# A change to a kernel

A Trainium2 kernel in raw Bass. Each change is traced through the code before it is run; then its result is given, and at the end why.

## The inputs

From the reference program:

~~~python
D_MODEL = 1024
BATCH = 1
SEQ = 128
DEPTH = 2
DEC_BATCH = 1
DEC_SEQ = 256
PAST_LEN = 128
GRID_W = 64
N_EVEN = (DEPTH + 1) // 2
N_ODD = DEPTH // 2
EPS = 1e-6
Q_BLOCK = 128
ROPE_THETA = 10000.0
SSD_HEADS = 16
SSD_HEADDIM = 64
SSD_INNER = SSD_HEADS * SSD_HEADDIM
SSD_GROUPS = 2
SSD_STATE = 64
SSD_CONV = 3
SSD_CHUNK = 128
SSD_CONV_DIM = SSD_INNER + 2 * SSD_GROUPS * SSD_STATE
MLA_HEADS = 8
MLA_Q_LORA = 256
MLA_KV_LORA = 128
MLA_NOPE = 64
MLA_ROPE = 32
MLA_V = 64
MLA_QK = MLA_NOPE + MLA_ROPE
EVEN_SPLITS = (SSD_INNER,
               SSD_INNER + SSD_CONV_DIM,
               SSD_INNER + SSD_CONV_DIM + SSD_HEADS,
               SSD_INNER + SSD_CONV_DIM + SSD_HEADS + MLA_Q_LORA)
E_IN = EVEN_SPLITS[-1] + MLA_KV_LORA + MLA_ROPE
E_OUT = SSD_INNER + MLA_HEADS * MLA_V
GQA_HEADS = 16
GQA_KV_HEADS = 4
GQA_HEAD_DIM = 64
ODD_SPLITS = (GQA_HEADS * GQA_HEAD_DIM, (GQA_HEADS + GQA_KV_HEADS) * GQA_HEAD_DIM)
O_OUT = GQA_HEADS * GQA_HEAD_DIM
TOP_K = 2
~~~

The reference program's inputs, by name, type and shape:

~~~text
x_prompt: float32 [1, 128, 1024]
x_sample: float32 [1, 256, 1024]
c: float32 [1, 1024]
state_ssd_fwd: float32 [1, 1, 16, 64, 64]
state_ssd_bwd: float32 [1, 1, 16, 64, 64]
cache_mla_ckv: float32 [1, 1, 128, 128]
cache_mla_kpe: float32 [1, 1, 128, 32]
cache_gqa_k: float32 [1, 1, 128, 4, 64]
cache_gqa_v: float32 [1, 1, 128, 4, 64]
c_ctx: float32 [1024]
g_mix: float32 [2, 1024]
g_ffn: float32 [2, 1024]
w_ada: float32 [2, 1024, 6144]
b_ada: float32 [2, 6144]
w_router: float32 [1024, 16]
router_bias: float32 [16]
w_exp_gate: float32 [2, 16, 1024, 256]
w_exp_up: float32 [2, 16, 1024, 256]
w_exp_down: float32 [2, 16, 256, 1024]
w_in_even: float32 [1, 1024, 2736]
ssd_conv_w: float32 [1, 3, 1280]
ssd_conv_b: float32 [1, 1280]
ssd_a_log_fwd: float32 [1, 16]
ssd_a_log_bwd: float32 [1, 16]
ssd_dt_bias_fwd: float32 [1, 16]
ssd_dt_bias_bwd: float32 [1, 16]
ssd_d: float32 [1, 16]
ssd_norm: float32 [1, 1024]
mla_q_a_norm: float32 [1, 256]
mla_w_q_b: float32 [1, 256, 768]
mla_kv_a_norm: float32 [1, 128]
mla_w_kv_b: float32 [1, 128, 1024]
mla_q_norm: float32 [1, 96]
mla_k_norm: float32 [1, 96]
w_out_even: float32 [1, 1536, 1024]
w_in_odd: float32 [1, 1024, 1536]
gqa_q_norm: float32 [1, 64]
gqa_k_norm: float32 [1, 64]
w_out_odd: float32 [1, 1024, 1024]
~~~

## The kernel

This version passes the check below. Parts that the changes do not touch are left out, as marked.

~~~python
import math
from contextlib import ExitStack
import numpy as np
import concourse.bass as bass
from concourse import mybir
P = 128
D = 1024
DC = D // P
T = 384
NT = T // P
DEPTH = 2
EPS = 1e-6
HS, PS, NS = 16, 64, 64
HG = HS // 2
HM, NOPE, ROPE, VM = 8, 64, 32, 64
QM = NOPE + ROPE
HQ, HKV, HD = 16, 4, 64
# ... lines 18 to 20 left out
CONV_C = 10
SLOT = 3072
RING = 8
N_ADA, N_INE, N_OUTE, N_MOE, N_INO, N_OUTO = 16, 7, 4, 32, 4, 3
# ... lines 25 to 47 left out
def build(nc, small_d, x_d, w_d, y_d, stf_d, stb_d, ckv_d, kpe_d, gk_d, gv_d):
# ... lines 49 to 51 left out
    AX = mybir.AxisListType
    MUL, ADD, SUB, MAX, MIN, EQ = ALU.mult, ALU.add, ALU.subtract, ALU.max, ALU.min, ALU.is_equal
    ctx = ExitStack()
    with ctx:
        sb = lambda name, n: ctx.enter_context(nc.sbuf_tensor(name, [P, n], f32))
        sem = lambda name: ctx.enter_context(nc.semaphore(name))
# ... lines 58 to 62 left out
        U_SIZE = 15110
        U = sb("U", U_SIZE)
        ps = ctx.enter_context(nc.psum_tensor("ps", [P, 8, 512], f32))
# ... lines 66 to 69 left out
        ident, ones = sm("ident"), sm("ones")
        tri = [sm("tri_f"), sm("tri_b")]
        mask = [sm("mask_f"), sm("mask_b")]
        def region(base, *widths):
            out, at = [], base
            for w in widths:
                out.append(U[:, at:at + w])
                at += w
            assert at <= U_SIZE, at
            return out
        mod = [misc[:, 0:96], misc[:, 96:192]]
        condS = misc[:, 192:208]
        AB = misc[:, 208:240]
        ssd_r = misc[:, 240:241]
# ... lines 84 to 89 stand in the diff
        oTy3 = oTy.rearrange("p (c t) -> p c t", c=8)
        oTm3 = oTm.rearrange("p (c t) -> p c t", c=4)
        latT = lat.rearrange("p (c t) -> p c t", c=3)
# ... lines 93 to 96 left out
        dec = [oTm[:, 0:512], oTm[:, 512:1024]]
        xw = ytok = oTm[:, 0:1024]
        ytmp = oTm[:, 1024:1536]
# ... lines 100 to 122 stand in the diff
        xgT3 = xgT.rearrange("p (b n) -> p b n", b=NT)
        yacc3 = yacc.rearrange("p (b n) -> p b n", b=NT)
        rt48 = [rt[:, 48 * i:48 * i + 48] for i in range(12)]
# ... lines 126 to 135 left out
        names = """in_small in_x cond_ready ada_done mod_ready sq_ready ss_used r_ready h_ready ab_ready slot_used job_done
            free_act free_dve chain_dve chain_act xr_ready xr_used xc_raw xc_ready z_ready lat_copied
            dk_copied e_in e_mid dt_ready cum_copied e_cum
# ... lines 139 to 145 stand in the diff
        slot_full = [sem(f"slot_full{i}") for i in range(RING)]
        steps = "au_done sil_ready act_ready tr_done trc_ready dn_done acc_ready".split()
        MAIN = {n: sem(n) for n in steps}
        OVER = {n: sem("over_" + n) for n in steps}
        outs = {n: sem("stored_" + n) for n in ("y", "stf", "stb", "ckv", "kpe", "gk", "gv")}
        jobs = []
        def job(name, by):
# ... lines 153 to 168 stand in the diff
                job(("dk",), "D")
                for c in range(CONV_C):
# ... lines 171 to 226 left out
        index = {n: i for i, (n, _) in enumerate(jobs)}
        assert len(index) == len(jobs)
        emptied, _cnt = [], {"A": 0, "D": 0}
        for n, by in jobs:
            _cnt[by] += 1
# ... lines 232 to 237 stand in the diff
        TILE = [slice(P * t, P * t + P) for t in range(NT)]
        SEG = [slice(0, P), slice(P, T)]
        block = ctx.enter_context(nc.Block())
        @block.sync
        def _(sp):
            def load(n, at, wait):
                if wait is not None:
                    sp.wait_ge(S["slot_used"], wait)
# ... lines 246 to 253 left out
            sp.wait_ge(S["x_new"], 4 * DC)
            sp.dma_start(y_d, xT[:, :, :]).then_inc(outs["y"], 16)
            for n in outs:
                sp.wait_ge(outs[n], 16)
        @block.tensor
        def _(pe):
            at = [0]
            def fill(*name):
                j = at[0]
                assert jobs[j][0] == name, (jobs[j], name)
                if j >= RB:
                    by, n = emptied[j - RB]
                    pe.wait_ge(free_of[by], n)
                at[0] += 1
                return bank(j)
            def filled(ins):
                ins.then_inc(S["job_done"], 1)
            def slot(n):
                pe.wait_ge(slot_full[n % RING], 16 * (n // RING + 1))
                return ring[:, n % RING, :]
            def used(ins):
# ... lines 275 to 293 stand in the diff
                for k in range(DC):
                    ins = mm(b[:, 0:T], ones, hT[:, k, :], start=(k == 0), stop=(k == DC - 1))
                filled(ins)
            def project(name, out, lhs, rhs, n=DC):
# ... lines 298 to 347 stand in the diff
                        b = fill("out", l, sum(cols[:j]) + m)
                        ins = project("out", b[:, 0:T], lambda k: w[:, k, P * m:P * m + P], src, n_k)
                        filled(ins)
                    pe.drain().then_inc(S["slot_used"], 1)
            def moe(l):
# ... lines 353 to 372 left out
                for by in "AD":
                    pe.wait_ge(free_of[by], max([n for o, n in emptied[:at[0]] if o == by]))
# ... lines 375 to 377 left out
                with pe.Fori(0, NG) as g:
# ... lines 379 to 434 left out
                    for e in range(GS):
# ... lines 436 to 440 left out
                        if e:
                            down(e - 1, MAIN, (e - 1) % 2, 2, 4, GS, e - 1)
                            pe.drain().then_inc(S["slot_used"], 2)
# ... lines 444 to 455 left out
                    pe.drain().then_inc(S["slot_used"], 2)
# ... lines 457 to 473 left out
            for s in range(N_INE):
                w = slot(S_INE + s).rearrange("p (k n) -> p k n", k=DC)
                for m in range(3):
                    c = 3 * s + m
                    if c < 13:
                        b = fill("xbc", c) if c < CONV_C else fill("lat", c - CONV_C)
                        filled(project("in", b[:, 0:T], lambda k: w[:, k, P * m:P * m + P], lambda k: hT[:, k, :]))
                if s >= 4:
                    lo = P if s == 4 else 0
                    for t in range(NT):
# ... lines 484 to 490 stand in the diff
                ins = mm(b[:, 48 * d:48 * d + 48], tri[d], e96[3][:, 48 * d:48 * d + 48], start=True, stop=True)
            filled(ins)
            b = fill("tot")
            filled(mm(b[:, 0:96], ones, e96[3], start=True, stop=True))
            pe.wait_ge(S["xc_ready"], CONV_C)
            nfull = 0
            for i, (t, full) in enumerate(STEPS):
# ... lines 498 to 505 left out
                if full:
# ... lines 507 to 509 left out
                    base = 8 * nfull
# ... lines 511 to 517 left out
                    def diag(u):
                        q, d = u // 2, u % 2
                        pe.wait_ge(S["s_ready"], base + u + 1)
# ... lines 521 to 526 left out
                    cums(0)
                    for u in range(8):
# ... lines 529 to 537 stand in the diff
                            if d == 0:
                                pe.wait_ge(S["st_done"], 1 if t == 1 else 2)
# ... lines 540 to 549 left out
                for d in STATES[i]:
                    pe.wait_ge(S["xw_ready"], sum(len(x) for x in STATES[:i]) + STATES[i].index(d) + 1)
                    b = fill("st", i, d)
# ... lines 553 to 561 stand in the diff
                ins = mm(b[:, 0:T], ones, lsq[:, T * k:T * k + T], start=(k == 0), stop=(k == 1))
            filled(ins)
            b = fill("sl", 1)
# ... lines 565 to 578 left out
            for s in range(4):
                src = latT[:, 2, TILE[s]] if s < NT else sm("ckv_cache")
# ... lines 581 to 584 left out
                for hh in range(2):
                    b = fill("kT", s, hh)
                    for h in range(4):
                        ins = pe.transpose(b[0:QM, P * h:P * h + P], mkt[:, QM * (4 * hh + h):QM * (4 * hh + h) + QM], ident)
# ... lines 589 to 595 stand in the diff
            pe.wait_ge(S["h_ready"], 3)
            for s in range(N_INO):
# ... lines 598 to 601 left out
                pe.drain().then_inc(S["slot_used"], 1)
# ... lines 603 to 616 left out
            for c in range(4):
                ins = pe.transpose(b[:, P * c:P * c + P], gkt[:, P * c:P * c + P], ident)
            filled(ins)
            pe.wait_ge(S["qkT_ready"], 2 * (NT + 4) + 3 * NT + 1)
# ... lines 621 to 627 stand in the diff
        def _(act):
            n_chain, n_taken = [0], [0]
            mine = [j for j, (_, by) in enumerate(jobs) if by == "A"]
            def link(ins):
                n_chain[0] += 1
                ins.then_inc(S["chain_act"], 1)
                act.wait_ge(S["chain_act"], n_chain[0])
            def take(*name):
                j = mine[n_taken[0]]
                assert jobs[j][0] == name, (jobs[j], name)
                act.wait_ge(S["job_done"], j + 1)
                n_taken[0] += 1
                return bank(j)
            def emptied_by(ins):
                ins.then_inc(S["free_act"], 1)
            def after(name):
                act.wait_ge(S["job_done"], index[name] + 1)
            A = act.activation
# ... lines 646 to 651 left out
            A(condS, sm("cond"), ACT.Silu).then_inc(S["cond_ready"], 1)
            def norm(l, i):
                if l == 0 and i == 0:
                    act.wait_ge(S["in_x"], 16)
                else:
                    act.wait_ge(S["x_new"], DC * (2 * l + i))
                A(hT, xT[:, :, :], ACT.Square).then_inc(S["sq_ready"], 1)
                b = take("ss", l, i)
                link(A(rn, b[:, 0:T], ACT.Ln, bias=EPS, scale=1.0 / D))
# ... lines 661 to 689 stand in the diff
            def moe(l):
                norm(l, 1)
                b = take("rt", l)
                A(rt48[0], b[:, 0:48], ACT.Exp, scale=-1.0).then_inc(S["rt_exp"], 1)
                act.wait_ge(S["rt_exp"], l + 1)
                act.sem_inc(S["free_act"], 1)
                for n in ("gk", "gv") if l else ():
                    act.wait_ge(outs[n], 16)
# ... lines 698 to 701 left out
                with act.Fori(0, NG) as g:
                    def count(per_group, n):
                        return g * per_group + (per_group * NG * l + n)
                    def gather(b):
                        act.wait_ge(S["xg_done"], count(NT, b + 1))
                        act.copy(S_sb[:, T * b:T * b + T], ps[:, 3, 0:T])
                        act.copy(xg, ps[:, 4:6, :].rearrange("p a n -> p (a n)")).then_inc(S["xg_copied"], 1)
                        act.wait_ge(S["xgT_done"], count(NT, b + 1))
                        act.copy(xgT3[:, b, 512:1024], ps[:, 3, :]).then_inc(S["xgT_by_act"], 1)
                    def silu(M, at_, bank_, per, n):
                        act.wait_ge(M["au_done"], count(per, n + 1))
                        A(sil_of[at_], ps[:, bank_, 0:256], ACT.Silu).then_inc(M["sil_ready"], 1)
                    def turned_act(M, at_, bank_t, per, n):
                        act.wait_ge(M["tr_done"], count(per, n + 1))
                        act.copy(actT_of[at_], ps[:, bank_t, 0:256]).then_inc(M["trc_ready"], 1)
# ... lines 717 to 725 left out
                    for e in range(GS):
# ... lines 727 to 729 left out
                        for b in (1, 2):
# ... lines 731 to 734 left out
                            with act.Else():
                                for k in ("sil_ready", "trc_ready"):
                                    if n:
# ... lines 738 to 743 stand in the diff
                act.wait_ge(S["xc_raw"], c + 1)
                A(xc3[:, c, :], xc3[:, c, :], ACT.Silu, bias=convb[:, c:c + 1]).then_inc(S["xc_ready"], 1)
            act.wait_ge(S["h_ready"], 1)
            for c in range(CONV_C):
# ... lines 748 to 753 left out
                act.copy(xr[c % 2][:, 130:386], b[:, P:T]).then_inc(S["xr_ready"], 1)
                act.wait_ge(S["xr_ready"], c + 1)
                act.sem_inc(S["free_act"], 1)
# ... lines 757 to 759 left out
            for i, (lo, w) in enumerate([(0, 256), (256, 384), (640, 384)]):
                for t in range(NT):
# ... lines 762 to 764 left out
                    act.sem_inc(S["free_act"], 1)
# ... lines 766 to 768 left out
            A(e96[1], e96[1], ACT.Ln, bias=1.0).then_inc(S["e_mid"], 1)
# ... lines 770 to 772 left out
            A(e96[8], e96[6], ACT.Exp).then_inc(S["e_cum"], 1)
            nfull = 0
            ssdn = sm("ssd_norm")
            for i, (t, full) in enumerate(STEPS):
# ... lines 777 to 783 left out
                act.wait_ge(S["free_act"], emptied[index[("bt", i)]][1])
                act.sem_inc(S["xtok_ready"], 1)
                if full:
                    for g in range(2):
                        b = take("g", i, g)
                        emptied_by(act.copy(Gs2[g], b[:, 0:P]))
                    act.wait_ge(S["free_act"], emptied[index[("g", i, 1)]][1])
                    act.sem_inc(S["g_ready"], 1)
# ... lines 792 to 797 stand in the diff
                    for k in range(2):
                        b = take("yT", i, k)
# ... lines 800 to 803 left out
            for k, n in ((0, 2 * P), (1, P)):
                b = take("sl", k)
                link(A(lr[k], b[:, 0:T], ACT.Ln, bias=EPS, scale=1.0 / n))
                act.sem_inc(S["free_act"], 1)
                A(lr[k], lr[k], ACT.Exp, scale=-0.5).then_inc(S["lr_ready"], 1)
            mkt3 = mkt.rearrange("p (h n) -> p h n", h=HM)
            def turn_qk(name, i, out):
                for hh in range(2):
                    b = take(name, i, hh)
                    act.copy(out(hh), b[0:QM, :].rearrange("p (h n) -> p h n", h=4)).then_inc(S["qkT_ready"], 1)
                    act.wait_ge(S["qkT_ready"], 2 * (i + (NT if name == "kT" else 0)) + hh + 1)
                    act.sem_inc(S["free_act"], 1)
            for t in range(NT):
# ... lines 817 to 819 left out
                act.wait_ge(S["free_act"], emptied[index[("q", t, 1)]][1])
# ... lines 821 to 823 left out
            for s in range(4):
                for hh in range(2):
                    b = take("kv", s, hh)
                    b3 = b[:, :].rearrange("p (h n) -> p h n", h=4)
                    act.copy(mkt3[:, 4 * hh:4 * hh + 4, 0:NOPE], b3[:, :, 0:NOPE])
                    emptied_by(act.copy(mv3[:, KSLOT[s], 256 * hh:256 * hh + 256].rearrange("p (h n) -> p h n", h=4), b3[:, :, NOPE:P]))
                act.wait_ge(S["free_act"], emptied[index[("kv", s, 1)]][1])
# ... lines 831 to 837 stand in the diff
                for t in range(NT):
                    b = take("in", s, t)
                    if s == 1 and t == 0:
                        act.wait_ge(S["xr_used"], 2)
                    act.copy(qkv3[:, t, 384 * s:384 * s + 384], b[:, 0:384]).then_inc(S["qkv_ready"], 1)
                    act.wait_ge(S["qkv_ready"], NT * (s // 2) + t + 1)
                    act.sem_inc(S["free_act"], 1)
            n_t = [2 * (NT + 4)]
            def turn_gqa(out, *name):
                b = take(*name)
                n_t[0] += 1
                act.copy(out, b[:, :].rearrange("p (h n) -> p h n", h=4)).then_inc(S["qkT_ready"], 1)
                act.wait_ge(S["qkT_ready"], n_t[0])
                act.sem_inc(S["free_act"], 1)
            for t in range(NT):
                qk_rsqrt(NT + 4 + 2 * t, gss[:, 0:HQ], HD, HD ** -0.5)
                for k in range(2):
                    turn_gqa(gqT3[:, 4 * k:4 * k + 4, TILE[t]], "gqT", t, k)
# ... lines 856 to 862 stand in the diff
            n_chain, n_taken = [0], [0]
            mine = [j for j, (_, by) in enumerate(jobs) if by == "D"]
            def link(ins):
                n_chain[0] += 1
                ins.then_inc(S["chain_dve"], 1)
                dve.wait_ge(S["chain_dve"], n_chain[0])
            def take(*name):
                j = mine[n_taken[0]]
                assert jobs[j][0] == name, (jobs[j], name)
                dve.wait_ge(S["job_done"], j + 1)
                n_taken[0] += 1
                return bank(j)
            def emptied_by(ins):
                ins.then_inc(S["free_dve"], 1)
            def after(*name):
                dve.wait_ge(S["job_done"], index[name] + 1)
            tt, ts, stt = dve.tensor_tensor, dve.tensor_scalar, dve.scalar_tensor_tensor
            def spread(ap, n):
                return ap.unsqueeze(2).broadcast_to([ap.shape[0], ap.shape[1], n])
            def over(ap, n):
                return ap.unsqueeze(1).broadcast_to([ap.shape[0], n, ap.shape[1]])
            def cut(ap, n):
                return ap.rearrange("p (h n) -> p h n", h=n)
# ... lines 886 to 892 stand in the diff
                g = sm("g_ffn" if i else "g_mix")[:, DC * l:DC * l + DC]
                sc = mod[l][:, 16 * (3 * i + 1):16 * (3 * i + 2)]
                sh = mod[l][:, 16 * 3 * i:16 * (3 * i + 1)]
# ... lines 896 to 905 left out
            def residual(l, part, name):
                gt = mod[l][:, 16 * part:16 * part + 16]
                for c in range(DC):
# ... lines 909 to 911 left out
                    ins.then_inc(S["x_new"], 1)
                    dve.wait_ge(S["x_new"], DC * (2 * l + (part == 5)) + c + 1)
                    dve.sem_inc(S["free_dve"], 1)
# ... lines 915 to 925 left out
            def qk_norm(n_step, x, nh, n, gain, ss, tmp, cos, sin, rope_at):
                link(tt(tmp, x, x, MUL))
                dve.tensor_reduce(ss, tmp, AX.X, ADD).then_inc(S["qk_sq"], 1)
                dve.wait_ge(S["qk_r"], n_step + 1)
                link(tt(x, x, spread(ss, n), MUL))
# ... lines 931 to 963 stand in the diff
                cut3 = lambda ap: ap.rearrange("p (t n) -> p t n", t=NT)
                link(ts(s, rt48[0], 1.0, None, ADD))
                link(dve.reciprocal(s, s))
# ... lines 967 to 1002 left out
                dve.sem_inc(S["free_dve"], 1)
                dve.sem_inc(S["flags_ready"], 1)
            def moe(l):
                norm(l, 1)
                for n in ("gk", "gv") if l else ("ckv", "kpe"):
                    dve.wait_ge(outs[n], 16)
# ... lines 1009 to 1013 left out
                with dve.Fori(0, NG) as g:
                    def count(per_group, n):
                        return g * per_group + (per_group * NG * l + n)
                    def gather(b):
# ... lines 1018 to 1021 left out
                        dve.tensor_copy(gslot[:, GS * b:GS * b + GS], ps[:, 6, 0:GS]).then_inc(S["gslot_ready"], 1)
                        dve.wait_ge(S["xgT_done"], count(NT, b + 1))
                        dve.tensor_copy(xgT3[:, b, 0:512], ps[:, 2, :]).then_inc(S["xgT_by_dve"], 1)
                    def product(e, b, M, at_, bank_, per, n):
                        dve.wait_ge(M["sil_ready"], count(per, n + 1))
                        stt(act_of[at_], ps[:, bank_, 256:512], gslot[:, GS * b + e:GS * b + e + 1],
                            sil_of[at_], MUL, MUL).then_inc(M["act_ready"], 1)
# ... lines 1029 to 1080 left out
                dve.sem_inc(S["x_new"], DC)
# ... lines 1082 to 1091 left out
            dve.wait_ge(S["free_dve"], 1)
            dve.sem_inc(S["dk_copied"], 1)
            cw = sm("conv_w")
            for c in range(CONV_C):
# ... lines 1096 to 1099 left out
                stt(o, r[:, 2:387], cw[:, 2 * CONV_C + c:2 * CONV_C + c + 1], o, MUL, ADD).then_inc(S["xc_raw"], 1)
# ... lines 1101 to 1116 left out
            dve.wait_ge(S["free_dve"], emptied[index[("cum",)]][1])
# ... lines 1118 to 1120 left out
            dve.wait_ge(S["free_dve"], emptied[index[("tot",)]][1])
# ... lines 1122 to 1125 left out
            for i, (t, full) in enumerate(STEPS):
                dve.wait_ge(S["xtok_ready"], i + 1)
                col = lambda d: slice(48 * d + HS * t, 48 * d + HS * t + HS)
                if full:
                    base = 8 * nfull
                    for d in range(2):
                        link(tt(cut(xdt[d], HS), cut(xtok, HS), spread(e96[2][:, col(d)], PS), MUL))
                    def segment(u):
                        q, d = u // 2, u % 2
                        b = take("bc", i, u)
                        if u >= 2:
                            dve.wait_ge(S["diag_done"], base + u - 1)
# ... lines 1138 to 1141 left out
                        dve.wait_ge(S["seg_ready"], base + u + 1)
                        dve.sem_inc(S["free_dve"], 1)
                    def scores(u):
                        q, d = u // 2, u % 2
                        dve.wait_ge(S["dec_ready"], base + u + 1)
                        if u == 0:
                            dve.wait_ge(S["g_ready"], nfull + 1)
                        tt(cut(dec[d], 4), cut(dec[d], 4), over(Gs2[q // 2], 4), MUL).then_inc(S["s_ready"], 1)
# ... lines 1150 to 1154 left out
                    dve.wait_ge(S["diag_done"], base + 8)
                    link(tt(cut(ytok, HS), cut(xtok, HS), spread(sm("d_skip"), PS), MUL))
                    link(tt(ytok, ytok, ps[:, 5:7, :].rearrange("p a n -> p (a n)"), ADD))
                    if t:
                        for d in range(2):
                            for g in range(2):
                                b = take("off", i, d, g)
                                link(tt(cut(ytmp, 8), cut(b[:, 0:512], 8), spread(e96[5][:, 48 * d + HS * t + 8 * g:48 * d + HS * t + 8 * g + 8], PS), MUL))
                                dve.sem_inc(S["free_dve"], 1)
                                link(tt(ytok[:, 512 * g:512 * g + 512], ytok[:, 512 * g:512 * g + 512], ytmp, ADD))
                    dve.wait_ge(S["z_ready"], 3 * NT)
                    tt(ytok, ytok, zs3[:, t, :], MUL).then_inc(S["ysq_ready"], 1)
                    dve.wait_ge(S["ynorm_ready"], nfull + 1)
                    ts(ytok, ytok, ssd_r[:, 0:1], None, MUL).then_inc(S["ynormed"], 1)
                    after("yT", i, 1)
                    nfull += 1
                for d in STATES[i]:
# ... lines 1172 to 1184 left out
                    dve.sem_inc(S["free_dve"], 1)
                    dve.sem_inc(S["st_done"], 1)
                dve.sem_inc(S["xtok_used"], 1)
            tt(lsq, lat, lat, MUL).then_inc(S["lsq_ready"], 1)
# ... lines 1189 to 1195 left out
            for k in range(NT + 4):
                s = k - NT
                dve.wait_ge(S["qt_copied"], k + 1)
                if s >= 0:
                    kpe = dk3[:, s, HS:48] if s < NT else sm("kpe_cache")
                    link(dve.tensor_copy(mkt3[:, :, NOPE:QM], over(kpe, HM)))
                t = k if s < 0 else s
                on = t in (1, 2)
# ... lines 1204 to 1210 stand in the diff
            norm(1, 0)
            for n in ("ckv", "kpe", "stf", "stb"):
                dve.wait_ge(outs[n], 16)
# ... lines 1214 to 1218 left out
            dve.wait_ge(S["free_dve"], emptied[index[("in", 2, NT - 1)]][1])
# ... lines 1220 to 1231 left out
                    step += 1
            after("gkT", NT - 1)
# ... lines 1234 to 1240 stand in the diff
        def _(pool):
            pool.wait_ge(S["dk_copied"], 1)
            pool.dma_start(kpe_d, dk3[:, 0, HS:48]).then_inc(outs["kpe"], 16)
            pool.wait_ge(S["st_done"], 4)
            pool.dma_start(stf_d, h0[0]).then_inc(outs["stf"], 16)
            pool.dma_start(stb_d, h0[1]).then_inc(outs["stb"], 16)
            pool.wait_ge(S["latn_ready"], 1)
            pool.dma_start(ckv_d, latT[:, 2, 0:P]).then_inc(outs["ckv"], 16)
            pool.wait_ge(S["qk_ready"], NT + 4 + 2)
            pool.dma_start(gk_d, qkv3[:, 0, 1024:1280]).then_inc(outs["gk"], 16)
            pool.dma_start(gv_d, qkv3[:, 0, 1280:1536]).then_inc(outs["gv"], 16)
# ... lines 1252 to 1268 left out
        for kind, parts in (("cos_", cos), ("sin_", sin)):
# ... lines 1270 to 1289 left out
    c.update(g_mix=_chunks(a["g_mix"]), g_ffn=_chunks(a["g_ffn"]), b_ada=_chunks(a["b_ada"]),
             conv_w=_chunks(a["ssd_conv_w"]), conv_b=_chunks(a["ssd_conv_b"]), ssd_norm=_chunks(a["ssd_norm"]),
             q_a_norm=_chunks(a["mla_q_a_norm"]), kv_a_norm=_chunks(a["mla_kv_a_norm"]),
             cond=np.stack([a["c_ctx"].reshape(DC, P), a["c"].reshape(DC, P)], axis=-1).transpose(1, 0, 2).reshape(P, 2 * DC),
             q_norm=_rows(a["mla_q_norm"]), k_norm=_rows(a["mla_k_norm"]), gq_norm=_rows(a["gqa_q_norm"]), gk_norm=_rows(a["gqa_k_norm"]),
             router_bias=_rows(a["router_bias"]),
# ... lines 1296 to 1320 left out
    ins = [nc.dram_tensor(n, v.shape, mybir.dt.from_np(v.dtype), kind="ExternalInput").ap() for n, v in arrays.items()]
# ... lines 1322 to 1331 left out
~~~

## The check

Each version is built for the chip and then run in the instruction-level simulator with its race detector on. The run must end, and the outputs must be finite and agree with the reference within bounds. A version can fail by a data race, a semaphore race, a deadlock, NaN or inf, wrong values, a read of memory that it has not written, or a refusal by the build. The simulator fills memory that was never written with NaN and refuses most reads of bytes that still belong to an earlier tile.

## Change 1, to the kernel above

~~~diff
--- before.py
+++ after.py
@@ -84,6 +84,7 @@
         zs, xc, oTy, oTm, lat, dk, e_sm = region(0, 3072, CONV_C * 385, 3072, 1536, 1152, 144, 1000)
         TAIL = 3072 + CONV_C * 385 + 3072 + 1536 + 1152 + 144 + 1000
         rn, = region(TAIL, 384)
+        mod_row = [U[0:2, TAIL + 896:TAIL + 1280], U[0:2, TAIL:TAIL + 384]]
         xr = [region(TAIL + 387 * i, 387)[0] for i in range(2)]
         zs3 = zs.rearrange("p (t n) -> p t n", t=NT)
         xc3 = xc.rearrange("p (c t) -> p c t", c=CONV_C)
@@ -100,23 +101,23 @@
         s_b1, Gs, Btok = region(TAIL, 512, 256, 128)
         h0 = [sm("h0")[:, 0:512], sm("h0")[:, 512:1024]]
         Gs2 = [Gs[:, 0:128], Gs[:, 128:256]]
-        mkT, mv, mPb = region(0, HM * 512, 4 * HM * VM, 768)
+        mkT, mv = region(0, HM * 512, 4 * HM * VM)
         mkT3 = mkT.rearrange("p (h n) -> p h n", h=HM)
         mv3 = mv.rearrange("p (s n) -> p s n", s=4)
         mqT3 = hTt[:, :].rearrange("p (h n) -> p h n", h=HM)
         msq = e_sm[:, 0:768]
-        mnm, mrs = e_sm[:, 768:816], e_sm[:, 816:864]
-        mkt, mot = region(TAIL, HM * QM, HM * VM)
-        mss = e_sm[:, 864:872]
+        mss = e_sm[:, 768:776]
+        mkt, = region(TAIL, HM * QM)
+        m_att = region(3072 + CONV_C * 385 + 3072 + 1536, 4 * 384, 2 * 896, 24, 24)
         lsq = hTt[:, 0:1152]
         lr = [mkT[:, 0:384], mkT[:, 384:768]]
-        qkv, gkT, gPb, gPTb, oT, gkt, gsq, got, odd_sm = region(
-            0, NT * 1536, HKV * 512, 768, 768, 3072, 512, 1024, 1024, 200)
+        qkv, gkT, oT, gkt, gsq, gP, gPT, gnm, grs, gss = region(
+            0, NT * 1536, HKV * 512, 3072, 512, 1024, 4 * 384, 2 * 896, 48, 48, 16)
+        g_att = [gP, gPT, gnm, grs]
         qkv3 = qkv.rearrange("p (t n) -> p t n", t=NT)
         gkT3 = gkT.rearrange("p (h n) -> p h n", h=HKV)
         gqT3 = hTt[:, :].rearrange("p (h n) -> p h n", h=8)
         oT3 = oT.rearrange("p (c t) -> p c t", c=8)
-        gnm, grs, gss = odd_sm[:, 0:48], odd_sm[:, 48:96], odd_sm[:, 96:112]
         htok, xg, xgT, S_sb, sel, yacc, sil, act_b, actT, rt = region(
             0, NT * D, D, NT * D, NT * T, NT * P, NT * D, 512, 512, 512, 1100)
         htok3 = htok.rearrange("p (t n) -> p t n", t=NT)
@@ -139,7 +140,7 @@
             xtok_ready xtok_used xdt_ready g_ready seg_ready dec_ready s_ready diag_done xw_ready st_done
             ytok_ready ysq_ready ynorm_ready ynormed yT_ready ssd_done lsq_ready lr_ready latn_ready
             qt_copied qk_sq qk_r qk_ready kt_nope qkT_ready
-            max_ready p_ready pt_ready pv_done o_tok o_ready x_new
+            max_ready e_ready p_ready pt_ready pv_done o_ready x_new row_done row_copied
             qkv_ready rt_exp gates_ready flags_ready
             sel_ready xg_done xg_copied gslot_ready xgT_done xgT_by_act xgT_by_dve ysum_ready sc_done sc_used gcur_ready""".split()
         S = {n: sem(n) for n in names}
@@ -153,16 +154,14 @@
             jobs.append((name, by))
         STEPS = [(2, False), (1, True), (2, True), (0, True)]
         STATES = [(1,), (0,), (), (0, 1)]
+        AHEAD = 3
         def attention_jobs(kind, heads):
-            units = [(t, h) for t in range(NT) for h in range(heads)]
-            job((kind, "s", 0), "A")
-            for u in range(len(units)):
-                if u + 1 < len(units):
-                    job((kind, "s", u + 1), "A")
-                job((kind, "pT", u), "D")
-                if units[u][1] == heads - 1:
-                    for k in range(heads // 8):
-                        job((kind, "oT", units[u][0], k), "A")
+            n = NT * heads
+            for u in range(n + AHEAD):
+                if u < n:
+                    job((kind, "s", u), "A")
+                if u >= AHEAD:
+                    job((kind, "pT", u - AHEAD), "A")
         for l in range(DEPTH):
             job(("ss", l, 0), "A")
             if l == 0:
@@ -232,6 +231,7 @@
             emptied.append((by, _cnt[by]))
         free_of = {"A": S["free_act"], "D": S["free_dve"]}
         bank = lambda j: ps[:, j % RB, :]
+        ADA_AT = {(i, u): n for n, (i, u) in enumerate([(i, u) for i in (1, 2, 3) for u in (0, 1, 3, 5, 6, 7)][:N_ADA])}
         KSLOT = [0, 2, 3, 1]
         KEYS = [(0, 128), (128, 384), (128, 384)]
         XC0 = [0, 129, 257]
@@ -275,19 +275,32 @@
                 ins.then_inc(S["slot_used"], 1)
             mm = pe.matmul
             def ada(l, j):
+                n = N_ADA * l + j
                 if j == 0:
                     pe.wait_ge(S["cond_ready"], 1)
                     if l:
                         pe.wait_ge(S["mod_ready"], l)
                 w = slot((S_ADA1 if l else S_ADA0) + j).rearrange("p (k n) -> p k n", k=DC)
+                row = ps[0:2, 7 if l else 5 + j % 2, 0:384]
+                if l and j:
+                    turn_row(l, j - 1)
+                elif j >= 2:
+                    pe.wait_ge(S["row_copied"], n - 1)
+                for k in range(DC):
+                    ins = mm(row, condS[:, 2 * k:2 * k + 2], w[:, k, :], start=(k == 0), stop=(k == DC - 1))
+                ins.then_inc(S["row_done"], 1)
+                pe.drain().then_inc(S["slot_used"], 1)
+                if not l and j:
+                    turn_row(l, j - 1)
+                if j == N_ADA - 1:
+                    turn_row(l, j)
+                    pe.drain().then_inc(S["ada_done"], 1)
+            def turn_row(l, j):
+                n = N_ADA * l + j
+                pe.wait_ge(S["row_copied"], n + 1)
                 for m in range(3):
-                    c = 2 * (3 * j + m)
-                    for k in range(DC):
-                        ins = mm(ps[:, 7, c:c + 2], w[:, k, P * m:P * m + P], condS[:, 2 * k:2 * k + 2],
-                                 start=(k == 0), stop=(k == DC - 1))
-                used(ins)
-                if j == N_ADA - 1:
-                    pe.drain().then_inc(S["ada_done"], 1)
+                    c = 384 + 2 * (3 * j + m)
+                    pe.transpose(ps[:, 7, c:c + 2], mod_row[0 if l else j % 2][:, P * m:P * m + P], ident[0:2, 0:2])
             def sum_squares(l, i):
                 pe.wait_ge(S["sq_ready"], 2 * l + i + 1)
                 b = fill("ss", l, i)
@@ -298,50 +311,40 @@
                 for k in range(n):
                     ins = mm(out, lhs(k), rhs(k), start=(k == 0), stop=(k == n - 1))
                 return ins
-            def attention(kind, heads, q_of, k_of, v_of, Pb, PTb, ot):
+            def attention(kind, heads, q_of, k_of, v_of, places):
+                Pb, PTb = places[:2]
                 base = 0 if kind == "mla" else NT * HM
-                tb = 0 if kind == "mla" else NT
-                units = [(t, h) for t in range(NT) for h in range(heads)]
-                def scores(u):
-                    t, h = units[u]
-                    k0, nk = KEYS[t]
-                    b = fill(kind, "s", u)
-                    filled(mm(b[:, 0:nk], q_of(t, h), k_of(h, k0, nk), start=True, stop=True))
-                def turn_p(u):
-                    t, h = units[u]
-                    nk = KEYS[t][1]
-                    pe.wait_ge(S["p_ready"], base + u + 1)
-                    b = fill(kind, "pT", u)
-                    for k in range(nk // P):
-                        ins = pe.transpose(b[:, P * k:P * k + P], Pb[:, 384 * (u % 2) + P * k:384 * (u % 2) + P * k + P], ident)
-                    filled(ins)
-                def values(u):
-                    t, h = units[u]
-                    k0, nk = KEYS[t]
-                    if h == 0 and t:
-                        pe.wait_ge(S["o_tok"], tb + t)
-                    pe.wait_ge(S["pt_ready"], base + u + 1)
-                    for k in range(nk // P):
-                        ins = mm(ps[:, 5 + h // 8, 64 * (h % 8):64 * (h % 8) + 64],
-                                 PTb[:, 384 * (u % 2) + P * k:384 * (u % 2) + P * k + P], v_of(k0 // P + k, h),
-                                 start=(k == 0), stop=(k == nk // P - 1))
-                    ins.then_inc(S["pv_done"], 1)
-                scores(0)
-                for u in range(len(units)):
-                    if u + 1 < len(units):
-                        scores(u + 1)
-                    turn_p(u)
-                    values(u)
-                    t, h = units[u]
-                    if h == heads - 1:
-                        pe.wait_ge(S["o_tok"], tb + t + 1)
-                        for k in range(heads // 8):
-                            b = fill(kind, "oT", t, k)
-                            for c in range(4):
-                                ins = pe.transpose(b[:, P * c:P * c + P], ot[:, 512 * k + P * c:512 * k + P * c + P], ident)
-                            filled(ins)
+                pairs = 0 if kind == "mla" else HM // 2
+                for u in range(NT * heads + AHEAD):
+                    if u < NT * heads:
+                        h, t = u // NT, u % NT
+                        k0, nk = KEYS[t]
+                        b = fill(kind, "s", u)
+                        filled(mm(b[:, 0:nk], q_of(t, h), k_of(h, k0, nk), start=True, stop=True))
+                    v = u - AHEAD
+                    if v >= 0:
+                        h, t = v // NT, v % NT
+                        pe.wait_ge(S["p_ready"], base + v + 1)
+                        b = fill(kind, "pT", v)
+                        for k in range(KEYS[t][1] // P):
+                            ins = pe.transpose(b[:, P * k:P * k + P], Pb[:, 384 * (v % 4) + P * k:384 * (v % 4) + P * k + P], ident)
+                        filled(ins)
+                        if t == 0 and h:
+                            values(kind, h - 1, base, pairs, v_of, PTb)
+                values(kind, heads - 1, base, pairs, v_of, PTb)
+            def values(kind, h, base, pairs, v_of, PTb):
+                pe.wait_ge(S["pt_ready"], base + NT * (h + 1))
+                pair = pairs + h // 2
+                if h % 2 == 0 and pair >= pairs + 2:
+                    pe.wait_ge(S["o_ready"], pair - 1)
+                r = slice(64 * (h % 2), 64 * (h % 2) + 64)
+                pt = PTb[:, 896 * (h % 2):896 * (h % 2) + 896]
+                mm(ps[r, 5 + pair % 2, 0:P], v_of(0, h), pt[:, 0:P], start=True, stop=True)
+                for k in range(NT):
+                    ins = mm(ps[r, 5 + pair % 2, P:T], v_of(1 + k, h), pt[:, P + 256 * k:P + 256 * k + 256], start=(k == 0), stop=(k == NT - 1))
+                ins.then_inc(S["pv_done"], 1)
             def project_out(l, n_k, cols, first, src):
-                pe.wait_ge(S["o_ready"], NT * (l + 1))
+                pe.wait_ge(S["o_ready"], HM // 2 + (HQ // 2 if l else 0))
                 for j, n in enumerate(cols):
                     w = slot(first + j)[:, 0:n_k * P * n].rearrange("p (k n) -> p k n", k=n_k)
                     for m in range(n):
@@ -484,7 +487,6 @@
                         b = fill("z", s - 4, t)
                         filled(project("z", b[:, 0:T - lo], lambda k: hT[:, k, TILE[t]], lambda k: w[:, k, lo:T]))
                 pe.drain().then_inc(S["slot_used"], 1)
-            ada_at = [0]
             pe.wait_ge(S["dt_ready"], 1)
             b = fill("cum")
             for d in range(2):
@@ -529,9 +531,8 @@
                         if u + 1 < 8:
                             cums(u + 1)
                         diag(u)
-                        if u % 8 in (0, 1, 3, 5, 6, 7) and ada_at[0] < N_ADA:
-                            ada(1, ada_at[0])
-                            ada_at[0] += 1
+                        if (i, u) in ADA_AT:
+                            ada(1, ADA_AT[i, u])
                     if t:
                         for d in range(2):
                             s_in = {(0, 1): h0[0], (0, 2): h0[0], (1, 2): h0[1], (1, 1): s_b1}[d, t]
@@ -553,9 +554,6 @@
                     for g in range(2):
                         ins = mm(b[64 * g:64 * g + 64, 0:512], Btok[:, 64 * g:64 * g + 64], xw[:, 512 * g:512 * g + 512], start=True, stop=True)
                     filled(ins)
-            while ada_at[0] < N_ADA:
-                ada(1, ada_at[0])
-                ada_at[0] += 1
             pe.wait_ge(S["lsq_ready"], 1)
             b = fill("sl", 0)
             for k in range(2):
@@ -589,7 +587,7 @@
                     filled(ins)
             pe.wait_ge(S["qkT_ready"], 2 * (NT + 4))
             attention("mla", HM, lambda t, h: mqT3[0:QM, h, TILE[t]], lambda h, k0, nk: mkT3[0:QM, h, k0:k0 + nk],
-                      lambda s, h: mv3[:, s, 64 * h:64 * h + 64], mPb, msq, mot)
+                      lambda s, h: mv3[:, s, 64 * h:64 * h + 64], m_att)
             project_out(0, 12, (2, 2, 2, 2), S_OUTE, lambda k: oTy3[:, k, :] if k < 8 else oTm3[:, k - 8, :])
             moe(0)
             sum_squares(1, 0)
@@ -621,7 +619,7 @@
             attention("gqa", HQ, lambda t, h: gqT3[64 * (h % 2):64 * (h % 2) + 64, h // 2, TILE[t]],
                       lambda h, k0, nk: gkT3[64 * (h % 2):64 * (h % 2) + 64, h // 4, k0:k0 + nk],
                       lambda s, h: (sm("v_cache")[:, 64 * (h // 4):64 * (h // 4) + 64] if s == 1 else
-                                    qkv3[:, {0: 0, 2: 1, 3: 2}[s], 1280 + 64 * (h // 4):1280 + 64 * (h // 4) + 64]), gPb, gPTb, got)
+                                    qkv3[:, {0: 0, 2: 1, 3: 2}[s], 1280 + 64 * (h // 4):1280 + 64 * (h // 4) + 64]), g_att)
             project_out(1, 8, (3, 3, 2), S_OUTO, lambda k: oT3[:, k, :])
             moe(1)
         @block.scalar
@@ -661,29 +659,36 @@
                 A(rn, rn, ACT.Exp, scale=-0.5).then_inc(S["r_ready"], 1)
                 act.wait_ge(S["r_ready"], 2 * l + i + 1)
                 act.sem_inc(S["free_act"], 1)
-            def attention(kind, heads, Pb, nm, rs, oT_of):
+            def attention(kind, heads, places):
+                Pb, PTb, nm, rs = places
                 base = 0 if kind == "mla" else NT * HM
-                units = [(t, h) for t in range(NT) for h in range(heads)]
-                for u, (t, h) in enumerate(units):
-                    b = take(kind, "s", u)
-                    act.wait_ge(S["max_ready"], base + u + 1)
-                    if u >= 2:
-                        after((kind, "pT", u - 2))
-                    nk = KEYS[t][1]
-                    A(Pb[:, 384 * (u % 2):384 * (u % 2) + nk], b[:, 0:nk], ACT.Exp, bias=nm[:, u:u + 1],
-                      accum_out=rs[:, u:u + 1]).then_inc(S["p_ready"], 1)
-                    act.wait_ge(S["p_ready"], base + u + 1)
-                    act.sem_inc(S["free_act"], 1)
-                    if h == 0 and t:
-                        turned(kind, heads, t - 1, oT_of)
-                turned(kind, heads, NT - 1, oT_of)
-            def turned(kind, heads, t, oT_of):
-                for k in range(heads // 8):
-                    b = take(kind, "oT", t, k)
-                    ins = act.copy(oT_of(t, k), b[:, 0:512].rearrange("p (c t) -> p c t", c=4))
-                    emptied_by(ins)
-                act.wait_ge(S["free_act"], emptied[index[(kind, "oT", t, heads // 8 - 1)]][1])
-                act.sem_inc(S["o_ready"], 1)
+                for n in ("ckv", "kpe") if kind == "mla" else ():
+                    act.wait_ge(outs[n], 16)
+                for u in range(NT * heads + AHEAD):
+                    if u < NT * heads:
+                        b = take(kind, "s", u)
+                        act.wait_ge(S["max_ready"], base + u + 1)
+                        if u >= 4:
+                            after((kind, "pT", u - 4))
+                        nk = KEYS[u % NT][1]
+                        A(Pb[:, 384 * (u % 4):384 * (u % 4) + nk], b[:, 0:nk], ACT.Exp, bias=nm[:, u:u + 1],
+                          accum_out=rs[:, u:u + 1]).then_inc(S["e_ready"], 1)
+                        act.wait_ge(S["e_ready"], base + u + 1)
+                        act.sem_inc(S["free_act"], 1)
+                    v = u - AHEAD
+                    if v >= 0:
+                        h, t = v // NT, v % NT
+                        b = take(kind, "pT", v)
+                        if t == 0 and h >= 2:
+                            act.wait_ge(S["pv_done"], base // NT + h - 1)
+                        pt = PTb[:, 896 * (h % 2):896 * (h % 2) + 896]
+                        out, src = pt[:, 0:P], b[:, 0:P]
+                        if t:
+                            out = pt[:, P:].rearrange("p (k q) -> p k q", k=3)[:, :, P * (t - 1):P * t]
+                            src = b[:, 0:384].rearrange("p (k q) -> p k q", k=3)
+                        act.copy(out, src).then_inc(S["pt_ready"], 1)
+                        act.wait_ge(S["pt_ready"], base + v + 1)
+                        act.sem_inc(S["free_act"], 1)
             def qk_rsqrt(n_step, ss, n, scale):
                 act.wait_ge(S["qk_sq"], n_step + 1)
                 rsqrt(ss, ss, n, scale).then_inc(S["qk_r"], 1)
@@ -738,6 +743,12 @@
                                         act.wait_ge(OVER[k], count(2 * GS, n))
                                     act.sem_inc(OVER[k], 1)
                     turned_act(MAIN, (GS - 1) % 2, 2, GS, GS - 1)
+            def copy_row(l, j):
+                n = N_ADA * l + j
+                act.wait_ge(S["row_done"], n + 1)
+                act.copy(mod_row[0 if l else j % 2], ps[0:2, 7 if l else 5 + j % 2, 0:384]).then_inc(S["row_copied"], 1)
+            for j in range(N_ADA):
+                copy_row(0, j)
             norm(0, 0)
             convb = sm("conv_b")
             def conv_silu(c):
@@ -792,6 +803,10 @@
                     for u in range(8):
                         act.wait_ge(S["seg_ready"], 8 * nfull + u + 1)
                         A(dec[u % 2], dec[u % 2], ACT.Exp).then_inc(S["dec_ready"], 1)
+                        if (i, u - 1) in ADA_AT:
+                            copy_row(1, ADA_AT[i, u - 1])
+                    if (i, 7) in ADA_AT:
+                        copy_row(1, ADA_AT[i, 7])
                     act.wait_ge(S["ysq_ready"], nfull + 1)
                     link(A(zs3[:, t, :], ytok, ACT.Square, accum_out=ssd_r))
                     rsqrt(ssd_r, ssd_r, D).then_inc(S["ynorm_ready"], 1)
@@ -831,7 +846,7 @@
                 act.sem_inc(S["qt_copied"], 1)
                 qk_rsqrt(NT + s, mss, QM, 1.0)
                 turn_qk("kT", s, lambda hh: mkT3[0:QM, 4 * hh:4 * hh + 4, P * KSLOT[s]:P * KSLOT[s] + P])
-            attention("mla", HM, mPb, mnm, mrs, lambda t, k: oTm3[:, :, TILE[t]])
+            attention("mla", HM, m_att)
             moe(0)
             norm(1, 0)
             for s in range(1, N_INO, 2):
@@ -856,7 +871,7 @@
                 qk_rsqrt(NT + 4 + 2 * t + 1, gss[:, 0:HKV], HD, 1.0)
                 turn_gqa(gkT3[:, :, P * KSLOT[t]:P * KSLOT[t] + P], "gkT", t)
             turn_gqa(gkT3[:, :, P * KSLOT[3]:P * KSLOT[3] + P], "gkT", 3)
-            attention("gqa", HQ, gPb, gnm, grs, lambda t, k: oT3[:, 4 * k:4 * k + 4, TILE[t]])
+            attention("gqa", HQ, g_att)
             moe(1)
         @block.vector
         def _(dve):
@@ -886,7 +901,7 @@
             def modulation(l):
                 dve.wait_ge(S["ada_done"], l + 1)
                 b_ada = sm("b_ada")[:, 48 * l:48 * l + 48]
-                tt(mod[l].rearrange("p (c n) -> p c n", n=2), ps[:, 7, 0:96].rearrange("p (c n) -> p c n", n=2),
+                tt(mod[l].rearrange("p (c n) -> p c n", n=2), ps[:, 7, 384:480].rearrange("p (c n) -> p c n", n=2),
                    spread(b_ada, 2), ADD).then_inc(S["mod_ready"], 1)
                 dve.wait_ge(S["mod_ready"], l + 1)
             def norm(l, i):
@@ -931,33 +946,32 @@
                 link(tt(x, x, over(gain, nh), MUL))
                 if cos is not None:
                     rope(x[:, :, rope_at:n], cos, sin, tmp[:, :, rope_at:n], nh, n - rope_at)
-            def attention(kind, heads, nm, rs, Pb, PTb, ot):
+            def attention(kind, heads, places, out):
+                Pb, PTb, nm, rs = places
                 base = 0 if kind == "mla" else NT * HM
-                units = [(t, h) for t in range(NT) for h in range(heads)]
-                def row_max(u):
-                    after(kind, "s", u)
-                    j = index[(kind, "s", u)]
-                    dve.tensor_reduce(nm[:, u:u + 1], bank(j)[:, 0:KEYS[units[u][0]][1]], AX.X, MAX, negate=True).then_inc(S["max_ready"], 1)
-                row_max(0)
-                for u, (t, h) in enumerate(units):
-                    nk = KEYS[t][1]
-                    if u + 1 < len(units):
-                        row_max(u + 1)
-                    b = take(kind, "pT", u)
-                    if u >= 2:
-                        dve.wait_ge(S["pv_done"], base + u - 1)
-                    dve.tensor_copy(PTb[:, 384 * (u % 2):384 * (u % 2) + nk], b[:, 0:nk]).then_inc(S["pt_ready"], 1)
-                    dve.wait_ge(S["pt_ready"], base + u + 1)
-                    dve.sem_inc(S["free_dve"], 1)
-                    if h == heads - 1:
-                        r = rs[:, heads * t:heads * t + heads]
-                        dve.wait_ge(S["pv_done"], base + u + 1)
-                        link(dve.reciprocal(r, r))
-                        if t:
-                            after(kind, "oT", t - 1, heads // 8 - 1)
-                        for k in range(heads // 8):
-                            ins = tt(cut(ot[:, 512 * k:512 * k + 512], 8), cut(ps[:, 5 + k, :], 8), spread(r[:, 8 * k:8 * k + 8], 64), MUL)
-                        ins.then_inc(S["o_tok"], 1)
+                pairs = 0 if kind == "mla" else HM // 2
+                for n in ("ckv", "kpe") if kind == "mla" else ():
+                    dve.wait_ge(outs[n], 16)
+                n_u = NT * heads
+                for u in range(n_u + 1):
+                    if u < n_u:
+                        after(kind, "s", u)
+                        dve.tensor_reduce(nm[:, u:u + 1], bank(index[(kind, "s", u)])[:, 0:KEYS[u % NT][1]], AX.X, MAX, negate=True).then_inc(S["max_ready"], 1)
+                    v = u - 1
+                    if v >= 0:
+                        nk = KEYS[v % NT][1]
+                        dve.wait_ge(S["e_ready"], base + v + 1)
+                        link(dve.reciprocal(rs[:, v:v + 1], rs[:, v:v + 1]))
+                        p = Pb[:, 384 * (v % 4):384 * (v % 4) + nk]
+                        ts(p, p, rs[:, v:v + 1], None, MUL).then_inc(S["p_ready"], 1)
+                    w = v - 8
+                    if w >= 0 and w % 6 == 0:
+                        pair_out(w // 6, pairs, base, out)
+                for k in range((n_u - 1 - 8) // 6 + 1, heads // 2):
+                    pair_out(k, pairs, base, out)
+            def pair_out(k, pairs, base, out):
+                dve.wait_ge(S["pv_done"], base // NT + 2 * k + 2)
+                dve.tensor_copy(out[:, k, :], ps[:, 5 + (pairs + k) % 2, 0:T]).then_inc(S["o_ready"], 1)
             def gates_of(l):
                 fw = sm("first_wins")
                 s, sel, msel, key, oh1, ms2, oh2 = rt48[1], rt48[2], rt48[3], rt48[4], rt48[5], rt48[6], rt48[7]
@@ -1204,7 +1218,7 @@
                 qk_norm(k, mkt3, HM, QM, sm("q_norm" if s < 0 else "k_norm"), mss, msq3,
                         rot("cos_e", t, ROPE) if on else None, rot("sin_e", t, ROPE) if on else None, NOPE)
                 dve.sem_inc(S["qk_ready"], 1)
-            attention("mla", HM, mnm, mrs, mPb, msq, mot)
+            attention("mla", HM, m_att, oTm3)
             modulation(1)
             residual(0, 2, "out")
             moe(0)
@@ -1234,7 +1248,7 @@
             for i in range(2):
                 link(dve.tensor_copy(cut(gkt, HKV)[:, :, 64 * i:64 * i + 64], cut(sm("k_cache"), HKV)))
             dve.sem_inc(S["qk_ready"], 1)
-            attention("gqa", HQ, gnm, grs, gPb, gPTb, got)
+            attention("gqa", HQ, g_att, oT3)
             residual(1, 2, "out")
             moe(1)
         @block.gpsimd
~~~

### Trace

1. Hunks in order.
 - Layout: `mod_row` added at TAIL+896 and TAIL. MLA's P, P-transposed, max and sum tiles move to `m_att`, `mss` moves, the GQA regions are re-cut.
 - Semaphores: `o_tok` goes; `e_ready`, `row_done` and `row_copied` come.
 - Jobs: attention becomes `s` u and `pT` u-3, all emptied by ACT. `ADA_AT` is added.
 - PE `ada`/`turn_row`: row in banks 5/6 (l=0) or 7 (l=1), turned into bank 7, columns 384 up.
 - PE `attention`/`values`: output transposed directly into banks 5/6. `project_out` gets a new count.
 - ACT: attention, `copy_row`. DVE: `modulation` columns, attention, `pair_out`.

2. Space. TAIL = 3072+3850+3072+1536+1152+144+1000 = 13826. `mod_row[0]` ends at 15106, below 15110. `m_att` starts at 11530: P to 13066, PT to 14858, then 24+24 to 14906. GQA: 4608, 6656, 9728, 10240, 11264, 12800, 14592, then 48+48+16 gives 14704. All fit. Two new semaphores net is small against the 256 on the core, of which some are reserved.

3. `ada` arithmetic. `row` is [2,384] from `condS` (K=128, M=2) and `w[:, k, :]` (384 wide, 8*384 = SLOT). A transpose of [2,128] with `ident[0:2, 0:2]` gives [128,2] at `384 + 2 * (3 * j + m)`; the last is 478:480. `modulation` reads 384:480, in the same order as before. The row group runs k=0..7 with no transpose between, so no bit clearing breaks it; finished data stays, since the Trainium skill's PSUM page says a start clears bits and not data.

4. l=0 order. j=0: bank 5, `row_done` 1. j=1: bank 6, `row_done` 2, then `turn_row(0, 0)` waits `row_copied` 1. j=2 waits `row_copied >= 1`, so bank 5 is free. Can ACT's `copy_row(0, 2)` overwrite `mod_row[0]` before row 0 was turned? It waits `row_done` 3, given by matmuls behind `turn_row(0, 0)`; the tensor-engine page states that matmuls finish in program order. j=15 turns 14 and 15, then drains into `ada_done`. The new ACT loop precedes `norm(0, 0)`. If PE did `sum_squares(0, 0)` before `ada(0, *)`, PE and ACT would block each other; that call order is in left-out lines and is not guessed at.

5. `rn` shares TAIL with `mod_row[1]`. ACT writes `rn` only after `take("ss", 0, 0)`; with the `ada` calls ahead of that job the turns are complete. `xr` comes later on the same chain.

6. l=1 order. `ADA_AT` takes 16 of 18 places: (1,0) is 0, (1,7) is 5, (2,0) is 6, (3,5) is 15. PE at (1,0) fills bank 7 after `mod_ready` 1. ACT copies it after Exp of u=1, which needs `seg_ready` for u=1; `cums(1)` was issued before `diag(0)`, so no cycle. PE at (1,1) turns row 0, then reuses bank 7 after `row_copied` 17. At (1,7) the copy is the one after the loop. At (3,5) PE waits `row_copied` 32 at once: ACT reaches it after Exp u=6, whose segment needs `cums(6)` (already issued) and diag 4 (done). Closed. ACT reads bank 7 only while PE is held before its next bank 7 write. The single `mod_row[0]` is protected because `row_done` of j follows the turn of j-1. The removed `while` had nothing left to run, as 18 places exceed 16.

7. `m_att` lies over `lat`, `dk`, `e_sm` and `mkt`. Can ACT write P while DMA still reads `latT[:, 2, 0:P]` or `dk3`? Both ACT and DVE wait `outs["ckv"]` and `outs["kpe"]` at 16; pool needs only earlier events for them. Compute readers: PE waits `qkT_ready` 14 before the first score, and ACT's first P write needs that score, so the `mkt` transposes, `lat` reads and DVE norms are behind. `oTy` (6922 to 9994) and `oTm` (9994 to 11530) are untouched.

8. Job ring. Five banks: order s0 s1 s2 s3 p0 s4 p1. Fill of s_u in the middle waits for p(u-6); fill of p(u-3) waits for s(u-2). ACT empties both in that order. ACT's s_u overwrites P slot u%4 after job pT u-4, issued in PE's trip u-1. PE `fill` and ACT `take` names match at u=0, 10 and n+2.

9. DVE against PE. DVE trip u finds the maximum of u, then normalises u-1 after `e_ready`. `p_ready` gates the transpose. The first `pair_out(0)` comes at v=8 and waits `pv_done` 2. PE gives it in trip 9 after pT 6, which needs `p_ready` 7 (DVE has given 9) and s7 emptied (its maximum is done). `values(1)` needs `pt_ready` 6, from ACT's trip 8, whose maximum is also done. No cycle. Tail: MLA (24-9)//6+1 = 3, loop gives pairs 0,1,2 and tail 3. GQA: 39//6+1 = 7, loop gives 0..6 and tail 7.

10. PT reuse: for h>=2 at t=0 ACT waits `pv_done` h-1, meaning head h-2 finished; GQA adds 24//3 = 8. PSUM reuse: MLA pair 2 waits `o_ready` 1; GQA pair 6 waits 5, which is four MLA pairs plus pair 0 of GQA. `project_out` waits 4, then 12. DVE reads one bank of 5/6 while PE writes the other.

11. Values. PT tile: 128 columns for t=0, then three blocks of 256 holding queries of t=1 and t=2: 896. The matmul with V (keys by 64) and PT gives 64 rows by queries, head h at rows 64*(h%2), chunk h//2, the layout the old transposes produced. Slot 0 serves t=0, slots 1..3 the rest, matching `KEYS`. Starts in the other half of the partitions touch other quadrants; in one half the 0:P group is closed before P:T starts. P is scaled per query row by `rs[:, v:v + 1]` before turning, equal to scaling afterwards.

12. GQA regions against neighbours. `gPT` covers `rn`; norm(1,0)'s reader DVE finishes before `h_ready` and the projections. MoE(1) writes follow `residual`, which needs all `out` jobs, so reads of `oT`, `gP` and `gPT` are over. `mss` at 768 replaces old `mnm` bytes; the printed lines show DVE and ACT reaching it under that name only in the later norm chain.

13. Weighing. No printed line yields a fault. The riskiest new access is ACT's P write over `lat` and `dk`, closed by the waits on `outs`; next is the bank 7 row reuse, closed by `turn_row`'s wait. The left-out order of the first `ada` calls and the hidden readers remain the residual risk. The forecast is that the version passes.

Verdict before the run: it passes the check (chance of passing: 84 in 100).

### Result

The version passed the check.

## Why change 1 passed

A near version failed with a data race:

~~~text
PsumBankConflict: PSUM bank conflict (core 0): Activation READ(ps) and the earlier PE WRITE(ps) both use PSUM bank 7, partitions 0-31, and nothing orders them: the earlier instruction is PE instruction #19 and engine Activation is only synchronized with PE instructions through #16.
Prior Instruction I-185 :  PE Matmult out=[dt.float32@ps_set+3972:[[4096, 128], [1, 2]]] in=[dt.float32@small_set:[[6679, 2], [1, 2]], dt.float32@U_set+14978:[[15110, 2], [1, 128]]] start_tensor_calc=True stop_tensor_calc=True is_transpose=True tile_size=(32, 128) tile_position=(0, 0) 
[cut]
~~~

From that version to this one:

~~~diff
--- before.py
+++ after.py
@@ -282,5 +282,5 @@
                         pe.wait_ge(S["mod_ready"], l)
                 w = slot((S_ADA1 if l else S_ADA0) + j).rearrange("p (k n) -> p k n", k=DC)
-                row = ps[0:2, 7 if l else 6 + j % 2, 0:384]
+                row = ps[0:2, 7 if l else 5 + j % 2, 0:384]
                 if l and j:
                     turn_row(l, j - 1)
@@ -747,5 +747,5 @@
                 n = N_ADA * l + j
                 act.wait_ge(S["row_done"], n + 1)
-                act.copy(mod_row[0 if l else j % 2], ps[0:2, 7 if l else 6 + j % 2, 0:384]).then_inc(S["row_copied"], 1)
+                act.copy(mod_row[0 if l else j % 2], ps[0:2, 7 if l else 5 + j % 2, 0:384]).then_inc(S["row_copied"], 1)
             for j in range(N_ADA):
                 copy_row(0, j)
~~~

The easiest place to break is the first modulation, where PE turns one row while ACT still copies the next. In `ada(0, 1)` PE finishes row 1, increments `row_done`, then `turn_row(l, j - 1)` waits only `row_copied` 1 and transposes row 0 into bank 7 from column 384. ACT's copy of row 1 needs only `row_done` 2, so nothing orders the two. `5 + j % 2` in both the matmul and the copy keeps rows in banks 5 and 6, clear of bank 7.

The near version had `6 + j % 2`, putting row 1 in bank 7. Its message fits: output `ps_set+3972` is 7*512 + 388, and input `U_set+14978` is `mod_row[0]` at 14722 plus 256, so this is the m=2 transpose of row 0. ACT was synchronized through #16, the last of sixteen row matmuls; the transpose is #19. The reader is likely the copy of row 1.

The deciding rule, in the message and in the Trainium skill's PSUM page, is bank by 32-partition quadrant: disjoint columns 0 to 383 and 388 to 389 give no protection. For l=1 bank 7 is safe because `turn_row` waits for the copy first. The passing version on a chip: not run.

The trace in hindsight. Step 4 decided it in part: it placed rows 0 and 1 in banks 5 and 6 and the turn of row 0 behind `row_copied` 1, but never set ACT's unordered read of row 1 against the transposes into bank 7. Step 6 made that comparison for l=1 only. Step 13 ranked the P write over `lat` and `dk` first, passing over the l=0 overlap. Steps 4 and 5 rested on the left-out order of the first `ada` calls, step 8 on five banks for the unprinted `RB`, step 12 on hidden readers; the pass settles these doubts for the simulator, with no deadlock or race found.

To carry over. When a change stages rows in PSUM and turns them into a shared bank while another engine copies the next row, list the banks of each write and each read in flight. Disjoint columns of one bank and quadrant, used by two engines, still need an ordering wait.
